# A change to a kernel

A Trainium2 kernel in Tile. Each change is traced through the code before it is run; then its result is given, and at the end why.

## The inputs

From the reference program:

~~~python
D_MODEL = 1024
BATCH = 1
SEQ = 1024
DEPTH = 2
DEC_BATCH = 8
DEC_SEQ = 4
PAST_LEN = 8192
PAGE_SIZE = 128
N_META = 16
N_EVEN = (DEPTH + 1) // 2
N_ODD = DEPTH // 2
D_SSM = D_MODEL // 2
SSM_GROUP = 16
N_SSM_GROUPS = D_SSM // SSM_GROUP
SSM_STATE = 64
D_SCONV = D_MODEL - D_SSM
SCONV_W = 3
D_IN_EVEN = D_SSM + 3 * D_SCONV
D_CONF = D_MODEL
CONF_W = 31
D_FF = ((8 * D_MODEL // 3 + 127) // 128) * 128
FFN_W = 3
EPS = 1e-6
kernel_name = 'hybrid_s5_shortconv_conformer_convffn_step'
_first_inputs = setup_inputs
_narrow_inputs = setup_inputs
~~~

The reference program's inputs, by name, type and shape:

~~~text
x_prompt: float32 [1, 1024, 1024]
x_sample: float32 [8, 4, 1024]
state_ssm_re: float32 [1, 8, 32, 64]
state_ssm_im: float32 [1, 8, 32, 64]
state_sconv: float32 [1, 8, 2, 512]
state_cconv: float32 [1, 8, 30, 1024]
state_ffn: float32 [2, 8, 2, 2816]
meta_tokens: float32 [16, 1024]
norm_mix: float32 [2, 1024]
norm_ffn: float32 [2, 1024]
norm_final: float32 [1024]
w_in_even: float32 [1, 1024, 2048]
ssm_lam_re: float32 [1, 32, 64]
ssm_lam_im: float32 [1, 32, 64]
ssm_log_dt: float32 [1, 32]
ssm_b_re: float32 [1, 32, 64, 16]
ssm_b_im: float32 [1, 32, 64, 16]
ssm_c_re: float32 [1, 32, 16, 64]
ssm_c_im: float32 [1, 32, 16, 64]
ssm_d: float32 [1, 512]
w_glu: float32 [1, 512, 512]
b_glu: float32 [1, 512]
w_sconv: float32 [1, 3, 512]
w_out_even: float32 [1, 1024, 1024]
w_conf_pw1: float32 [1, 1024, 2048]
b_conf_pw1: float32 [1, 2048]
w_conf_dw: float32 [1, 31, 1024]
conf_ln_g: float32 [1, 1024]
conf_ln_b: float32 [1, 1024]
w_conf_pw2: float32 [1, 1024, 1024]
b_conf_pw2: float32 [1, 1024]
w_ffn_up: float32 [2, 1024, 5632]
w_ffn_conv: float32 [2, 3, 2816]
w_ffn_down: float32 [2, 2816, 1024]
~~~

## The kernel

This version passes the check below.

~~~python
import math
from contextlib import ExitStack
import numpy as np
import concourse.bacc as bacc
import concourse.bass as bass
import concourse.tile as tile
from concourse import mybir
from concourse.bass_utils import run_bass_kernel_spmd
from concourse.masks import make_identity
F32 = mybir.dt.float32
F32R = mybir.dt.float32r
I32 = mybir.dt.int32
AF = mybir.ActivationFunctionType
ALU = mybir.AluOpType
PSUM = bass.MemoryType.PSUM
DRAM = bass.MemoryType.DRAM
P = 128
D = 1024
KT = D // P
NP_ = 1040
NS = 8
DS = 4
T = NP_ + NS * DS
T0 = (0, 512)
TN = (512, 560)
HP1 = NP_ - TN[0]
BLK = (((0, 512),), ((0, 280), (280, 280)))
CHK = {512: (128, 4), 560: (112, 5), 280: (70, 4)}
BOTH = (0, 1)
ORDER_U = ((0, 0), (1, 0), (2, 0), (0, 1), (1, 1), (2, 1), (3, 0), (3, 1))
FF = 2816
FT = FF // P
Q = 8
NC = NP_ // Q
G = 32
GP = G // 2
ST = 64
SI = 16
UC = NC + 2 * NS
YC = NC + NS
APAD = 2 + NP_ + NS * 6
EPS = 1e-6
PI = math.pi
W31 = 30
MUL, ADD, SUB = ALU.mult, ALU.add, ALU.subtract
NXT, NXH, NTT, NVT = 16, 32, 15, 8
WB = 3
SW = 584
def grp(lo, hi, n):
    return [list(range(f, f + n)) for f in range(lo, hi, n)]
GROUPS = (grp(0, 2, 2) + grp(2, FT, 4), grp(0, 20, 4) + grp(20, FT, 2))
def build(nc, tc, ctx, a):
    sm = ctx.enter_context(tc.tile_pool(name="sm", bufs=1))
    sl = ctx.enter_context(tc.tile_pool(name="sl", bufs=1))
    wp = ctx.enter_context(tc.tile_pool(name="wp", bufs=3))
    ps = ctx.enter_context(tc.tile_pool(name="ps", bufs=1, space=PSUM))
    dr = ctx.enter_context(tc.tile_pool(name="dr", bufs=1, space=DRAM))
    V, A, PL, PE, SY = nc.vector, nc.scalar, nc.gpsimd, nc.tensor, nc.sync
    COUNT = {"x": NXT, "xh": NXH, "t": NTT, "v": NVT}
    def slot(tag, name, shape, dt=F32):
        if isinstance(shape, int):
            shape = [P, TN[shape]]
        n = math.prod(shape[1:])
        assert n <= SW
        t = sl.tile([P, SW], dt, tag=tag, name=name, bufs=COUNT[tag])
        v = t[:shape[0], :n]
        if len(shape) > 2:
            n = " ".join(f"d{i}" for i in range(len(shape) - 1))
            v = v.rearrange(f"p ({n}) -> p {n}", **{f"d{i}": shape[i + 1] for i in range(len(shape) - 2)})
        return v
    def small(name, shape):
        return sm.tile(shape, F32, tag=name, name=name)
    def bank(name, tag="aux"):
        return ps.tile([P, 512], F32, tag=tag, name=name, bufs=2 if tag == "aux" else 6)
    def load(name, shape):
        t = small(name, shape)
        SY.dma_start(t, a[name])
        return t
    def tt(o, x, y, op, e=V):
        return e.tensor_tensor(o, x, y, op=op)
    def bc_(ap, n, shape):
        return ap.unsqueeze(n).to_broadcast(shape)
    state = dict(n=0)
    def weight(name, idx, e=None):
        raw = wp.tile([P, 1024], F32, tag="raw", name="raw", bufs=2)
        SY.dma_start(raw, a[name][idx])
        h = wp.tile([P, 1024], F32R, tag="wh", name="wh", bufs=WB)
        l = wp.tile([P, 1024], F32R, tag="wl", name="wl", bufs=WB)
        A.activation(h, raw, AF.Copy)
        if e is None:
            e = (V, PL)[state["n"] % 2]
            state["n"] += 1
        tt(l, raw, h.bitcast(F32), SUB, e)
        return h, l
    def dense(pairs, hf, blk=None):
        blk = blk or BLK[hf]
        banks = [bank("mm", "mm") for _ in blk]
        n = len(pairs)
        for k, (wh, wl, x) in enumerate(pairs):
            for i in range(3):
                xx = x[hf][1 if i == 1 else 0]
                for b, (t0, n_) in enumerate(blk):
                    PE.matmul(banks[b][:, :n_], wl if i == 2 else wh, xx[:, t0:t0 + n_],
                              start=(k == 0 and i == 0), stop=(k == n - 1 and i == 2))
        return banks
    def wslice(w, k):
        return w[0][:, k * P:(k + 1) * P], w[1][:, k * P:(k + 1) * P]
    def full_k(w, xs, hf):
        return dense([wslice(w, k) + (xs[k],) for k in range(KT)], hf)
    def split(src, name, hf, scale=None, tag="xh"):
        h = slot(tag, name + "h", hf, F32R)
        l = slot(tag, name + "l", hf, F32R)
        if scale is None:
            A.activation(h, src, AF.Copy)
            tt(l, src, h.bitcast(F32), SUB)
        else:
            A.activation(h, src, AF.Copy, scale=scale)
            V.scalar_tensor_tensor(l, src, scale, h.bitcast(F32), op0=MUL, op1=SUB)
        return h, l
    def evac(dst, banks, rs, hf):
        for b, (t0, n) in enumerate(BLK[hf]):
            mk = tt(dst[:, t0:t0 + n], banks[b][:, :n], rs[:, t0:t0 + n], MUL)
        return mk
    def ntok(hf):
        return TN[0] if hf == 0 else HP1
    def tick(*marks):
        if "fill" not in state:
            return
        with ExitStack() as st:
            for m in marks:
                st.enter_context(tc.issue_after(m.ins))
            for f in state["fill"]:
                f[2] += f[1]
                while f[2] >= 1:
                    f[2] -= 1
                    next(f[0], None)
    def fill(*gens):
        state["fill"] = [[g, r, 0.0] for g, r in gens]
    def drain():
        for f in state.pop("fill", ()):
            for _ in f[0]:
                pass
    class Norm:
        def __init__(self):
            self.acc = {}
        def add(self, x, hf, eng=PL):
            sq = slot("t", "sq", list(x.shape))
            A.activation(sq, x, AF.Square)
            if hf not in self.acc:
                self.acc[hf] = sq
            else:
                tt(self.acc[hf], self.acc[hf], sq, ADD, eng)
        def rstd(self, hf):
            return inv_std(self.acc.pop(hf))
    def inv_std(acc, tag="t"):
        w, n = CHK[acc.shape[1]]
        b = bank("nrm")
        for c in range(n):
            PE.matmul(b[:w, c:c + 1], acc[:, c * w:(c + 1) * w], ones[:, 0:1], start=True, stop=True)
        z = sm.tile([P, 4, 5], F32, tag="nrs", name="nrs", bufs=2)
        v, y, q, h = [z[:w, i, :n] for i in range(4)]
        V.tensor_scalar(v, b[:w, :n], EPS, None, op0=ADD)
        V.tensor_scalar(y.bitcast(I32), v.bitcast(I32), -0.5, 1597463007.0, op0=MUL, op1=ADD)
        V.tensor_scalar(h, v, -0.5, None, op0=MUL)
        for _ in range(3):
            tt(q, y, y, MUL)
            tt(q, q, h, MUL)
            V.scalar_tensor_tensor(y, q, 1.5, y, op0=ADD, op1=MUL)
        dg = slot(tag, "dg", [w, n, w])
        tt(dg, bc_(ident[:w, :w], 1, [w, n, w]), bc_(y, 2, [w, n, w]), MUL)
        r = slot(tag, "rstd", list(acc.shape))
        for c0 in range(0, n, 4):
            m = min(4, n - c0)
            b = bank("bcs")
            for c in range(m):
                PE.matmul(b[:, c * w:(c + 1) * w], one1[:w], dg[:, c0 + c], start=True, stop=True)
            A.activation(r[:, c0 * w:(c0 + m) * w], b[:, :m * w], AF.Copy)
        return r
    warm = small("warm", [P, 1])
    PL.memset(warm, 0.0)
    A.activation(warm, warm, AF.Copy)
    gam = load("gam", [P, 5, KT])
    wu = [weight("w_in", 0, V)]
    pk = slot("t", "pk", [P, 36, GP])
    npk = [0]
    def carve(n):
        npk[0] += n
        return pk[:, npk[0] - n:npk[0]]
    lpk = carve(3)
    lre, lim, ldt = [lpk[:, i] for i in range(3)]
    xs = [[None, None] for _ in range(KT)]
    xraw = [[None, None] for _ in range(KT)]
    for hf in BOTH:
        for k in range(KT):
            x = xraw[k][hf] = slot("x", "x", hf)
            SY.dma_start(x, a["x"][:, k, T0[hf]:T0[hf] + TN[hf]])
            if hf == 0 and k == 5:
                wu.append(weight("w_in", 1, V))
            if hf == 1 and k == 2:
                wu.append(weight("w_in", 2, PL))
        if hf == 0:
            SY.dma_start(lpk, a["lpk"])
    bcb, bcc = slot("t", "bcb", [P, 2, GP, SI]), slot("t", "bcc", [P, 2, GP, SI])
    SY.dma_start(bcb, a["bc"][:, 0:2])
    SY.dma_start(bcc, a["bc"][:, 2:4])
    h0 = load("h0", [P, 2, GP, NS])
    dmat = load("dmat", [32, GP])
    dmask = load("dmask", [32, SI])
    ident = small("ident", [P, P])
    make_identity(nc, ident)
    ones = small("ones", [P, P])
    PL.memset(ones, 1.0 / D)
    mult = small("mult", [P, 16])
    for n in range(8):
        PL.memset(mult[:, n:n + 1], float(8 - n))
        PL.memset(mult[:, 8 + n:9 + n], float(8 << n))
    one1 = small("one1", [P, P])
    PL.memset(one1, 1.0)
    scin = load("sconv_in", [P, 4, NS, 2])
    scw = load("w_sconv", [P, 4, 3])
    scout = small("scout", [P, 4, NS + 1, 2])
    zcar = small("zcar", [P, 4, 2])
    rstd = []
    def prepare(hf):
        for k in range(KT):
            x = xraw[k][hf]
            xs[k][hf] = split(x, "xn", hf, gam[:, 0, k:k + 1])
            sq = slot("t", "sq", hf) if hf == 0 else x
            if hf == 0:
                tt(sq, x, x, MUL, PL)
            else:
                A.activation(sq, x, AF.Square)
            if k:
                tt(acc, acc, sq, ADD, (V, PL)[hf])
            else:
                acc = sq
        rstd.append(inv_std(acc))
    pst = small("pst", [P, 2, GP])
    sst = small("sst", [P, 2, GP, NS])
    prepare(0)
    prepare(1)
    du = [dr.tile([P, Q, UC], F32, tag=f"du{q}", name=f"du{q}") for q in range(4)]
    dk = [dr.tile([32, 4, 240], F32, tag=f"dk{q}", name=f"dk{q}") for q in range(4)]
    dy = [dr.tile([P, 8, YC], F32, tag=f"dy{q}", name=f"dy{q}") for q in range(4)]
    db = [dr.tile([P, T], F32, tag=f"db{q}", name=f"db{q}") for q in range(4)]
    zz = slot("v", "zz", [32, 4, 240 - P])
    PL.memset(zz, 0.0)
    for q in range(4):
        SY.dma_start(dk[q][:, :, P:240], zz)
    def s5_const(q):
        g0 = 4 * q
        gs = slice(g0, g0 + 4)
        x1 = slot("v", "xv", [P, 4, Q, SI])
        vb = [slot("v", "vb", [P, 4, Q, SI]) for _ in range(2)]
        pr, pi = [bc_(pw[c][:, 1:9, gs].rearrange("p n g -> p g n"), 3, [P, 4, Q, SI]) for c in range(2)]
        br, bi = [bc_(bb[:, c, gs], 2, [P, 4, Q, SI]) for c in range(2)]
        tt(vb[0], pr, br, MUL)
        tt(x1, pi, bi, MUL)
        tt(vb[0], vb[0], x1, SUB)
        tt(vb[1], pr, bi, MUL)
        tt(x1, pi, br, MUL)
        tt(vb[1], vb[1], x1, ADD)
        ws = [slot("x", "ws", [P, 4, P]) for _ in range(2)]
        for c in range(2):
            b = bank("tr")
            for g in range(4):
                PE.transpose(b[:, g * P:(g + 1) * P], vb[c][:, g].rearrange("p r i -> p (r i)"), ident)
            A.activation(ws[c].rearrange("p g m -> p (g m)"), b, AF.Copy)
        et = [slot("x", "et", [P, 4, NC]) for _ in range(2)]
        x1 = slot("v", "xe", [P, 2, 4, NC // 2])
        ee = PL if q else V
        ee.memset(et[0][:, :, 0:1], 1.0)
        ee.memset(et[1][:, :, 0:1], 0.0)
        n, i = 1, 0
        while n < NC:
            m = min(n, NC - n)
            wr, wi = [bc_(t[:, 8 + i, gs], 2, [P, 4, m]) for t in (cosa, sina)]
            for o, (p, r) in enumerate(((wr, wi), (wi, wr))):
                eo, y = et[o][:, :, n:n + m], x1[:, o, :, 0:m]
                tt(eo, et[0][:, :, 0:m], p, MUL, ee)
                tt(y, et[1][:, :, 0:m], r, MUL, ee)
                tt(eo, eo, y, ADD if o else SUB, ee)
            n, i = n + m, i + 1
        x1 = slot("v", "x1", [P, 4, 9, SI])
        oc = [slot("x", "oc", [P, 4, 9, SI]) for _ in range(2)]
        pr, pi, ni = [bc_(t[:, :, gs].rearrange("p n g -> p g n"), 3, [P, 4, 9, SI]) for t in (pw[0], pw[1], npw)]
        cr, ci = [bc_(bcc[:, c, gs], 2, [P, 4, 9, SI]) for c in range(2)]
        tt(oc[0], pr, cr, MUL, PL)
        tt(x1, pi, ci, MUL, PL)
        tt(oc[0], oc[0], x1, SUB, PL)
        tt(oc[1], pr, ci, MUL, PL)
        tt(x1, ni, cr, MUL, PL)
        tt(oc[1], x1, oc[1], SUB, PL)
        kp = slot("v", "kp", [32, 4, P])
        b = bank("kt")
        for g in range(4):
            for c in range(2):
                PE.matmul(b[0:32, g * P:(g + 1) * P], bd[c][:, g0 + g],
                          oc[c][:, g, 1:9].rearrange("p n o -> p (n o)"), start=(c == 0), stop=(c == 1))
        A.activation(kp, b[0:32].rearrange("p (g n) -> p g n", g=4), AF.Copy)
        tt(kp[:, :, 112:128], kp[:, :, 112:128], dm[:, g0:g0 + 4], ADD)
        SY.dma_start(dk[q][:, :, 0:P], kp)
        return ws, oc, et
    def cj(t, hf, b):
        t0, n = BLK[hf][b]
        n = min(n, ntok(hf) - t0)
        return t[:, t0:t0 + n].rearrange("p (c j) -> p c j", j=Q), (T0[hf] + t0) // Q, n // Q
    def sj(t, o=HP1):
        return t[:, o:o + NS * DS].rearrange("p (s j) -> p s j", j=DS)
    SB = HP1 - BLK[1][1][0]
    ups = {}
    def u_tile(q, hf):
        if hf == 0:
            ups[q] = [slot("t", "up", [P, 4, UC]) for _ in range(2)]
            PL.memset(ups[q][0][:, :, 0:NS], 0.0)
            PL.memset(ups[q][1][:, :, NS + NC:], 0.0)
        up = ups[q]
        if q == len(wu):
            wu.append(weight("w_in", q))
        banks = full_k(wu[q], xs, hf)
        for b in range(len(BLK[hf])):
            r, c0, n = cj(rstd[hf], hf, b)
            v = banks[b][:, :n * Q].rearrange("p (c j) -> p c j", j=Q)
            for jh in range(2):
                js = slice(4 * jh, 4 * jh + 4)
                tt(up[jh][:, :, NS + c0:NS + c0 + n].rearrange("p j c -> p c j"), v[:, :, js], r[:, :, js], MUL)
        if hf == 1:
            s, rs = sj(banks[1], SB), sj(rstd[1])
            tt(up[1][:, :, 0:NS].rearrange("p j c -> p c j"), s, rs, MUL)
            tt(up[0][:, :, NS + NC:].rearrange("p j c -> p c j"), s, rs, MUL)
            for jh in range(2):
                SY.dma_start(du[q][:, 4 * jh:4 * jh + 4], up[jh])
    def s5_main(q, cst):
        ws, oc, et = cst
        gs = slice(4 * q, 4 * q + 4)
        u = [slot("x", "u", [P, 4, UC]) for _ in range(2)]
        for g in range(8):
            SY.dma_start(u[g // 4][:, g % 4], du[q][g * SI:(g + 1) * SI].rearrange("i j c -> j i c"))
        s = [slot("x", "ss", [P, 4, YC]) for _ in range(2)]
        for c in range(2):
            for gg in range(2):
                b = bank("s")
                bv = b[:, :2 * YC].rearrange("p (g n) -> p g n", g=2)
                for g in range(2):
                    for g2 in range(2):
                        PE.matmul(bv[g2 * ST:(g2 + 1) * ST, g], ws[c][:, 2 * gg + g, g2 * ST:(g2 + 1) * ST],
                                  u[gg][:, 2 * g + g2, 0:YC], start=True, stop=True)
                A.activation(s[c][:, 2 * gg:2 * gg + 2], bv, AF.Copy)
        hp = [slot("v", "hp", [P, 4, YC]) for _ in range(2)]
        for c in range(2):
            PL.memset(hp[c][:, :, 0:1], 0.0)
        x1 = slot("v", "xr", [P, 4, NC])
        er, ei = et
        sp = [t[:, :, NS:] for t in s]
        hv = [t[:, :, 1:1 + NC] for t in hp]
        tt(hv[0], er, sp[0], MUL)
        tt(x1, ei, sp[1], MUL)
        tt(hv[0], hv[0], x1, ADD)
        tt(hv[1], er, sp[1], MUL)
        tt(x1, ei, sp[0], MUL)
        tt(hv[1], hv[1], x1, SUB)
        for c in range(2):
            for g in range(4):
                V.tensor_tensor_scan(sp[c][:, g], rho[:, 4 * q + g:4 * q + g + 1].to_broadcast([P, NC]),
                                     hv[c][:, g], 0.0, op0=MUL, op1=ADD)
        tt(hv[0], er, sp[0], MUL)
        tt(x1, ei, sp[1], MUL)
        tt(hv[0], hv[0], x1, SUB)
        tt(hv[1], er, sp[1], MUL)
        tt(x1, ei, sp[0], MUL)
        tt(hv[1], hv[1], x1, ADD)
        for c in range(2):
            A.activation(pst[:, c, gs].unsqueeze(2), hp[c][:, :, NC:NC + 1], AF.Copy)
            A.activation(hp[c][:, :, NC:], h0[:, c, gs], AF.Copy)
            tt(sst[:, c, gs], sst[:, c, gs], s[c][:, :, 0:NS], ADD)
        tm = [slot("v", "tm", [P, 4, P]) for _ in range(2)]
        for g in range(8):
            gp, g2 = divmod(g, 2)
            src = dk[q][g2 * SI:(g2 + 1) * SI, gp]
            win = bass.AP(src.tensor, src.offset, [[SI, Q], [src.ap[0][0], SI], [1, P]])
            SY.dma_start(tm[g // 4][:, g % 4], win)
        for gg in range(2):
            y = slot("v", "y", [P, 4, YC])
            for g2 in range(2):
                hs = slice(g2 * ST, (g2 + 1) * ST)
                b = bank("y")
                bv = b[:, :2 * YC].rearrange("p (g n) -> p g n", g=2)
                for i in range(2):
                    gp = 2 * gg + i
                    PE.matmul(bv[:, i], tm[gg][:, 2 * i + g2], u[gg][:, 2 * i + g2, NS:], start=True, stop=False)
                    for c in range(2):
                        PE.matmul(bv[:, i], oc[c][hs, gp, 0:8].rearrange("p n o -> p (n o)"), hp[c][hs, gp],
                                  start=False, stop=(c == 1))
                A.activation(y[:, g2:4:2], bv, AF.Gelu_apprx_tanh)
            SY.dma_start(dy[q][:, 4 * gg:4 * gg + 4], y)
    def conv3(dst, src, w, n):
        A.activation(dst[:, :n], src[:, 0:n], AF.Copy, scale=w[:, 0:1])
        for k in (1, 2):
            mk = V.scalar_tensor_tensor(dst[:, :n], src[:, k:k + n], w[:, k:k + 1], dst[:, :n], op0=MUL, op1=ADD)
        return mk
    def s6(t, n):
        return t[:, n:n + 6 * NS].rearrange("p (s j) -> p s j", j=6)
    def last2(t, n):
        return t[:, n - 6:n + 6 * NS].rearrange("p (s j) -> p s j", j=6)[:, :, 4:6]
    zc = {}
    def z_gate(i, hf, wx, wc):
        xb, gc = slot("t", "xb", hf), slot("t", "gc", hf)
        evac(xb, full_k(wx, xs, hf), rstd[hf], hf)
        evac(gc, full_k(wc, xs, hf), rstd[hf], hf)
        n = ntok(hf)
        tp = slot("t", "tp", [P, 2 + n + (6 * NS if hf else 0)])
        if hf == 0:
            PL.memset(tp[:, 0:2], 0.0)
        else:
            PL.tensor_copy(tp[:, 0:2], zcar[:, i])
            PL.tensor_copy(s6(tp, 2 + n)[:, :, 0:2], scin[:, i])
            tt(s6(tp, 2 + n)[:, :, 2:6], sj(xb), sj(gc), MUL)
        tt(tp[:, 2:2 + n], xb[:, :n], gc[:, :n], MUL)
        if hf:
            PL.tensor_copy(scout[:, i], last2(tp, 2 + n))
        else:
            PL.tensor_copy(zcar[:, i], tp[:, n:n + 2])
        c = slot("t", "c", [P, n + (2 + 6 * NS if hf else 0)])
        conv3(c, tp, scw[:, i], n + (6 * NS if hf else 0))
        zc[i, hf] = c
    def z_out(i, hf, wb):
        n, c = ntok(hf), zc.pop((i, hf))
        g = slot("t", "gb", hf)
        evac(g, full_k(wb, xs, hf), rstd[hf], hf)
        tt(g[:, :n], g[:, :n], c[:, :n], MUL)
        if hf:
            tt(sj(g), sj(g), s6(c, 2 + n)[:, :, 0:4], MUL)
        SY.dma_start(db[i][:, T0[hf]:T0[hf] + TN[hf]], g)
    def z_tiles(i, halves):
        wx, wc = weight("w_in", 4 + i), weight("w_in", 12 + i)
        for hf in halves:
            z_gate(i, hf, wx, wc)
        wb = weight("w_in", 8 + i)
        for hf in halves:
            z_out(i, hf, wb)
    for q, hf in ORDER_U:
        u_tile(q, hf)
    dt, are, aim, mag, em1, kk, xx = [carve(1)[:, 0] for _ in range(7)]
    ki = small("ki", [P, GP]).bitcast(I32)
    MAGIC = 12582912.0
    def nearest(o, x, f):
        V.tensor_scalar(o, x, f, MAGIC, op0=MUL, op1=ADD)
        V.tensor_scalar(o, o, MAGIC, None, op0=SUB)
    def reduce_(x, k, c, bits):
        c1 = math.floor(c * 2 ** bits) / 2 ** bits
        c2 = math.floor((c - c1) * 2 ** (2 * bits)) / 2 ** (2 * bits)
        for part in (c1, c2, c - c1 - c2):
            V.scalar_tensor_tensor(x, k, -part, x, op0=MUL, op1=ADD)
    def series(o, x, n):
        V.tensor_scalar(o, x, 1.0 / math.factorial(n), None, op0=MUL)
        for i in range(n - 1, 0, -1):
            V.scalar_tensor_tensor(o, o, 1.0 / math.factorial(i), x, op0=ADD, op1=MUL)
    V.tensor_scalar(xx, ldt, -87.0, 88.0, op0=ALU.max, op1=ALU.min)
    nearest(kk, xx, 1.0 / math.log(2.0))
    reduce_(xx, kk, math.log(2.0), 10)
    series(dt, xx, 8)
    V.tensor_scalar(ki, kk, 127.0, 8388608.0, op0=ADD, op1=MUL)
    V.scalar_tensor_tensor(dt, dt, 1.0, ki.bitcast(F32), op0=ADD, op1=MUL)
    tt(are, lre, dt, MUL)
    tt(aim, lim, dt, MUL)
    V.tensor_scalar(xx, are, -88.0, 1.0 / 128, op0=ALU.max, op1=MUL)
    series(em1, xx, 8)
    for _ in range(7):
        V.scalar_tensor_tensor(em1, em1, 2.0, em1, op0=ADD, op1=MUL)
    V.tensor_scalar(mag, em1, 1.0, None, op0=ADD)
    nearest(kk, aim, 1.0 / (2 * PI))
    reduce_(aim, kk, 2 * PI, 8)
    ang = slot("t", "ang", [P, 2, 16, GP])
    an, ak = ang[:, 0], ang[:, 1]
    tt(an, bc_(aim, 1, [P, 16, GP]), bc_(mult, 2, [P, 16, GP]), MUL)
    nearest(ak, an, 1.0 / (2 * PI))
    reduce_(an, ak, 2 * PI, 8)
    V.tensor_scalar(an, an, 3.1415925, -3.1415925, op0=ALU.min, op1=ALU.max)
    trig = slot("t", "trig", [P, 2, 16, GP])
    cosa, sina = trig[:, 0], trig[:, 1]
    A.activation(sina, an, AF.Sin)
    A.activation(ak, an, AF.Sin, scale=0.5)
    V.scalar_tensor_tensor(ak, ak, -2.0, ak, op0=MUL, op1=MUL)
    V.tensor_scalar(cosa, ak, 1.0, None, op0=ADD)
    cm1 = ak[:, 7]
    pk2 = slot("t", "pk2", [P, 36, GP])
    pw = [pk2[:, 0:9], pk2[:, 9:18]]
    npw, mp = pk2[:, 18:27], pk2[:, 27:35]
    V.tensor_scalar(mp[:, 7], mag, 1.0, None, op0=MUL)
    tt(mp[:, 6], mag, mag, MUL)
    tt(mp[:, 4:6], mp[:, 6:8], bc_(mp[:, 6], 1, [P, 2, GP]), MUL)
    tt(mp[:, 0:4], mp[:, 4:8], bc_(mp[:, 4], 1, [P, 4, GP]), MUL)
    rho = mp[:, 0]
    PL.memset(pw[0][:, 8], 1.0)
    PL.memset(pw[1][:, 8], 0.0)
    tt(pw[0][:, 0:8], mp, cosa[:, 0:8], MUL)
    tt(pw[1][:, 0:8], mp, sina[:, 0:8], MUL)
    V.tensor_scalar(npw, pw[1], -1.0, None, op0=MUL)
    t1 = carve(4)
    nre = carve(1)[:, 0]
    tt(nre, em1, cosa[:, 7], MUL)
    tt(nre, nre, cm1, ADD)
    nim = pw[1][:, 7]
    tt(t1[:, 0], lre, lre, MUL)
    tt(t1[:, 1], lim, lim, MUL)
    tt(t1[:, 0], t1[:, 0], t1[:, 1], ADD)
    V.reciprocal(t1[:, 0], t1[:, 0])
    ff = carve(2)
    tt(t1[:, 1], nre, lre, MUL)
    tt(t1[:, 2], nim, lim, MUL)
    tt(t1[:, 1], t1[:, 1], t1[:, 2], ADD)
    tt(ff[:, 0], t1[:, 1], t1[:, 0], MUL)
    tt(t1[:, 1], nim, lre, MUL)
    tt(t1[:, 2], nre, lim, MUL)
    tt(t1[:, 1], t1[:, 1], t1[:, 2], SUB)
    tt(ff[:, 1], t1[:, 1], t1[:, 0], MUL)
    bb, bt = slot("t", "bb", [P, 2, GP, SI]), slot("t", "bt", [P, 2, GP, SI])
    fr, fi = [bc_(ff[:, c], 2, [P, GP, SI]) for c in range(2)]
    tt(bt[:, 0], bcb[:, 0], fr, MUL)
    tt(bt[:, 1], bcb[:, 1], fi, MUL)
    tt(bb[:, 0], bt[:, 0], bt[:, 1], SUB)
    tt(bt[:, 0], bcb[:, 1], fr, MUL)
    tt(bt[:, 1], bcb[:, 0], fi, MUL)
    tt(bb[:, 1], bt[:, 0], bt[:, 1], ADD)
    bd = [slot("t", "bd", [P, GP, 2 * SI]) for _ in range(2)]
    for c in range(2):
        PL.memset(bd[c], 0.0)
        for g2 in range(2):
            hp = slice(g2 * ST, (g2 + 1) * ST)
            PL.tensor_copy(bd[c][hp, :, g2 * SI:(g2 + 1) * SI], bb[hp, c])
    dm = small("dm", [32, GP, SI])
    tt(dm, bc_(dmat, 2, [32, GP, SI]), bc_(dmask, 1, [32, GP, SI]), MUL, PL)
    p4r, p4i = [bc_(pw[c][:, 4], 2, [P, GP, NS]) for c in range(2)]
    hm = slot("v", "hm", [P, 2, GP, NS])
    for c in range(2):
        tt(sst[:, c], p4r, h0[:, c], MUL, PL)
        tt(hm[:, c], p4i, h0[:, 1 - c], MUL, PL)
        tt(sst[:, c], sst[:, c], hm[:, c], ADD if c else SUB, PL)
    cst = [s5_const(0), s5_const(1)]
    s5_main(0, cst[0])
    z_tiles(0, BOTH)
    s5_main(1, cst[1])
    cst.append(s5_const(2))
    z_tiles(1, BOTH)
    s5_main(2, cst[2])
    cst.append(s5_const(3))
    s5_main(3, cst[3])
    for hf in BOTH:
        for i in (2, 3):
            z_tiles(i, (hf,))
    SY.dma_start(a["o_pst"], pst)
    SY.dma_start(a["o_sst"], sst)
    SY.dma_start(a["o_sconv"], scout)
    def residual(get_pairs, done, xres, halves, bias=None, blk=None):
        for m in range(KT):
            pairs = get_pairs(m)
            for hf in halves:
                bl = blk or BLK[hf]
                banks = dense(pairs, hf, bl)
                x = xres[m][hf]
                for b, (t0, n) in enumerate(bl):
                    o = x[:, t0:t0 + n]
                    if bias is None:
                        mk = tt(o, banks[b][:, :n], o, ADD)
                    else:
                        mk = V.scalar_tensor_tensor(o, banks[b][:, :n], bias[:, m:m + 1], o, op0=ADD, op1=ADD)
                if done:
                    done(m, x[:, bl[0][0]:t0 + n], hf)
            tick(mk)
    xres = [[None, None] for _ in range(KT)]
    ybs = [[None, None] for _ in range(4)]
    def pairs_out(part, src):
        cur = {}
        def get(m):
            u, r = divmod(m, 2)
            if u not in cur:
                cur[u] = weight("w_out", part * 4 + u)
            return [wslice(cur[u], 4 * r + k) + (src[k],) for k in range(4)]
        return get
    for hf in BOTH:
        for i in range(4):
            yb = slot("t", "yb", hf)
            SY.dma_start(yb, db[i][:, T0[hf]:T0[hf] + TN[hf]])
            ybs[i][hf] = split(yb, "ybs", hf)
        for m in range(KT):
            x = xres[m][hf] = slot("x", "xr", hf)
            SY.dma_start(x, a["x"][:, m, T0[hf]:T0[hf] + TN[hf]])
        residual(pairs_out(0, ybs), None, xres, (hf,))
    bglu = load("b_glu", [P, 4])
    def views(yt, t, hf):
        c0, n = T0[hf] // Q, ntok(hf) // Q
        r = []
        for jh in range(2):
            o = t[:, :n * Q].rearrange("p (c j) -> p c j", j=Q)[:, :, 4 * jh:4 * jh + 4]
            r.append((yt[jh][:, :, c0:c0 + n].rearrange("p j c -> p c j"), o))
        if hf == 1:
            r.append((yt[0][:, :, NC:].rearrange("p j s -> p s j"), sj(t)))
        return r
    yat, yal = [], []
    for q in range(4):
        yt = []
        for jh in range(2):
            ya = slot("v", "ya", [P, 4, YC])
            for j in range(4):
                jj = 7 - (4 * jh + j)
                SY.dma_start(ya[:, j], dy[q][jj * SI:(jj + 1) * SI].rearrange("o g c -> g o c"))
            yt.append(ya)
        yat.append(yt)
        yal.append([None, None])
    for hf in BOTH:
        for q in range(4):
            h, l = slot("xh", "yah", hf, F32R), slot("xh", "yal", hf, F32R)
            for src, o in views(yat[q], h, hf):
                A.activation(o, src, AF.Copy)
            for (src, o), (_, hh) in zip(views(yat[q], l, hf), views(yat[q], h, hf)):
                tt(o, src, hh.bitcast(F32), SUB)
            yal[q][hf] = (h, l)
    wg = [weight("w_glu", m2) for m2 in range(2)]
    yfs = [[None, None] for _ in range(4)]
    for hf in BOTH:
        sgs = []
        for mi in range(4):
            banks = dense([wslice(wg[mi // 2], (mi % 2) * 4 + k) + (yal[k],) for k in range(4)], hf)
            sg = slot("t", "sg", hf)
            for b, (t0, n) in enumerate(BLK[hf]):
                A.activation(sg[:, t0:t0 + n], banks[b][:, :n], AF.Sigmoid, bias=bglu[:, mi:mi + 1])
            for src, o in views(yat[mi], sg, hf):
                tt(o, src, o, MUL)
            sgs.append(sg)
        for mi in range(4):
            yfs[mi][hf] = split(sgs[mi], "yf", hf)
    def next_norm(gi):
        nm = Norm()
        xs = [[None, None] for _ in range(KT)]
        def done(m, x, hf):
            xs[m][hf] = split(x, "xn", hf, gam[:, gi, m:m + 1])
            nm.add(x, hf)
        return nm, xs, done
    nm, xs0, done = next_norm(2)
    residual(pairs_out(1, yfs), done, xres, BOTH)
    rs0 = [nm.rstd(hf) for hf in BOTH]
    class FFN:
        def __init__(self, layer, xs, rs):
            self.layer, self.xs, self.rs = layer, xs, rs
            self.fw = sm.tile([P, FT, 3], F32, tag="fw", name="fw")
            SY.dma_start(self.fw, a["w_fconv"][layer])
            self.fin = sm.tile([P, FT, NS, 2], F32, tag="fin", name="fin")
            SY.dma_start(self.fin, a["ffn_in"][layer])
            self.fout = sm.tile([P, FT, NS + 1, 2], F32, tag="fout", name="fout")
            self.carry = sm.tile([P, FT, 2], F32, tag="carry", name="carry")
        def up(self, f, hf):
            rs, fw, n = self.rs[hf], self.fw[:, f], ntok(hf)
            o = 2 + n
            banks = full_k(weight("w_up", (self.layer * FT + f) * 2), self.xs, hf)
            ap = slot("t", "ap", [P, o + (6 * NS if hf else 0)])
            if hf == 0:
                PL.memset(ap[:, 0:2], 0.0)
            else:
                PL.tensor_copy(ap[:, 0:2], self.carry[:, f])
                PL.tensor_copy(s6(ap, o)[:, :, 0:2], self.fin[:, f])
            for b, (t0, nb) in enumerate(BLK[hf]):
                nb = min(nb, n - t0)
                tt(ap[:, 2 + t0:2 + t0 + nb], banks[b][:, :nb], rs[:, t0:t0 + nb], MUL)
            if hf:
                tt(s6(ap, o)[:, :, 2:6], sj(banks[1], SB), sj(rs), MUL)
                PL.tensor_copy(self.fout[:, f], last2(ap, o))
            else:
                PL.tensor_copy(self.carry[:, f], ap[:, n:n + 2])
            nc_ = n + (6 * NS if hf else 0)
            c = slot("t", "c", [P, nc_ + 2])
            mk = conv3(c, ap, fw, nc_)
            tick(mk)
            s = slot("t", "s", hf)
            A.activation(s[:, :n], c[:, :n], AF.Silu)
            if hf:
                A.activation(sj(s), s6(c, o)[:, :, 0:4], AF.Silu)
            banks = full_k(weight("w_up", (self.layer * FT + f) * 2 + 1), self.xs, hf)
            g = slot("t", "g", hf)
            mk = evac(g, banks, rs, hf)
            tick(mk)
            tt(s, s, g, MUL, PL)
            return {hf: split(s, "h", hf, tag="t")}
        def down(self, fs, hs, hf, done, tail=None):
            n, cur = len(fs), {}
            def get(m):
                u, r = divmod(m * n, KT)
                if u not in cur:
                    cur[u] = weight("w_down", self.layer * FT + fs[0] + u)
                return [wslice(cur[u], r + i) + (hs[i],) for i in range(n)]
            if not tail:
                return residual(get, done, xres, (hf,))
            for b in BLK[hf]:
                residual(get, done, xres, (hf,), blk=(b,))
                tail(hf, *b)
        def run(self, hf, done=None, tail=None):
            groups = GROUPS[self.layer]
            hs = [self.up(f, hf) for f in groups[0]]
            for i, fs in enumerate(groups):
                more = i + 1 < len(groups)
                nxt = [self.up(groups[i + 1][0], hf)] if more else []
                self.down(fs, hs, hf, *((None, None) if more else (done, tail)))
                if more:
                    nxt += [self.up(f, hf) for f in groups[i + 1][1:]]
                hs = nxt
        def finish(self):
            SY.dma_start(a["o_ffn"][self.layer], self.fout)
    f0 = FFN(0, xs0, rs0)
    nm1, xs1, done1 = next_norm(1)
    rs1 = [None, None]
    f0.run(0, done1)
    rs1[0] = nm1.rstd(0)
    bp1 = load("b_pw1", [P, 2, KT])
    cw = load("w_dw", [P, KT, 31])
    lng, lnb = load("ln_g", [P, KT]), load("ln_b", [P, KT])
    bp2 = load("b_pw2", [P, KT])
    vps = [[None, None] for _ in range(KT)]
    vss = [None] * KT
    vcar = small("vcar", [P, KT, W31])
    def pw1(hf):
        for i in range(KT):
            sg = slot("t", "sg", hf)
            evac(sg, full_k(weight("w_pw1", KT + i), xs1, hf), rs1[hf], hf)
            A.activation(sg, sg, AF.Sigmoid, bias=bp1[:, 1, i:i + 1])
            aa = slot("t", "aa", hf)
            evac(aa, full_k(weight("w_pw1", i), xs1, hf), rs1[hf], hf)
            n = ntok(hf)
            vp = slot("v", "vp", [P, W31 + n])
            vps[i][hf] = vp
            if hf == 0:
                PL.memset(vp[:, 0:W31], 0.0)
            else:
                PL.tensor_copy(vp[:, 0:W31], vcar[:, i])
            b = bp1[:, 0, i:i + 1]
            V.scalar_tensor_tensor(vp[:, W31:], aa[:, :n], b, sg[:, :n], op0=ADD, op1=MUL)
            if hf == 0:
                PL.tensor_copy(vcar[:, i], vp[:, n:])
            else:
                if i % 2 == 0:
                    vss[i:i + 2] = [v for v in [slot("t", "vs", [P, 2, NS, W31 + DS])] for _ in range(2)]
                vs = vss[i] = vss[i][:, i % 2]
                SY.dma_start(vs[:, :, 0:W31], a["cconv_in"][:, i])
                V.scalar_tensor_tensor(vs[:, :, W31:], sj(aa), b, sj(sg), op0=ADD, op1=MUL)
                SY.dma_start(a["o_cp"][:, i], vp[:, HP1:])
                SY.dma_start(a["o_cs"][:, i], vs[:, :, DS:])
    def conv_tile(i, hf, cts, on_pool):
        c = slot("xh", "cv", hf)
        cts[i] = c
        n = ntok(hf)
        vp = vps[i][hf]
        for k in range(31):
            w = cw[:, i, k:k + 1]
            if on_pool:
                t = c if k == 0 else slot("xh", "cp", hf)
                A.activation(t[:, :n], vp[:, k:k + n], AF.Copy, scale=w)
                if k:
                    tt(c[:, :n], c[:, :n], t[:, :n], ADD, PL)
            elif k == 0:
                V.tensor_scalar(c[:, :n], vp[:, 0:n], w, None, op0=MUL)
            else:
                V.scalar_tensor_tensor(c[:, :n], vp[:, k:k + n], w, c[:, :n], op0=MUL, op1=ADD)
            yield
        if hf == 1:
            for s0 in (0, 4):
                win = slot("xh", "win", [P, 4, DS, 31])
                for j in range(DS):
                    tt(win[:, :, j], vss[i][:, s0:s0 + 4, j:j + 31], bc_(cw[:, i], 1, [P, 4, 31]), MUL,
                       V if on_pool else PL)
                V.tensor_reduce(sj(c)[:, s0:s0 + 4], win, axis=mybir.AxisListType.X, op=ADD)
            yield
    def lnorm(cts, out, hf):
        def mean(ts):
            acc = slot("xh", "lacc", hf)
            tt(acc, ts[0], ts[1], ADD, PL)
            for t in ts[2:]:
                tt(acc, acc, t, ADD, PL)
            r = []
            for t0, n in BLK[hf]:
                b = bank("mu")
                PE.matmul(b[:, :n], ones, acc[:, t0:t0 + n], start=True, stop=True)
                r.append(b)
            return r
        mu = mean(cts)
        mus = slot("xh", "mus", hf)
        for b, (t0, n) in enumerate(BLK[hf]):
            A.activation(mus[:, t0:t0 + n], mu[b][:, :n], AF.Copy)
        acc = None
        for i in range(KT):
            tt(cts[i], cts[i], mus, SUB)
            sq = slot("xh", "sq", hf)
            A.activation(sq, cts[i], AF.Square)
            if acc is None:
                acc = sq
            else:
                tt(acc, acc, sq, ADD, PL)
            yield
        lr = inv_std(acc, "xh")
        for i in range(KT):
            tt(cts[i], cts[i], lr, MUL, PL)
            A.activation(cts[i], cts[i], AF.Silu, scale=lng[:, i:i + 1], bias=lnb[:, i:i + 1])
            out.append(cts[i])
            yield
    def convs(hf, out):
        cts = [None] * KT
        own = ((0, 1, 3, 4, 6, 7), (2, 5))
        def chain(on_pool):
            for i in own[on_pool]:
                yield from conv_tile(i, hf, cts, on_pool)
        gv, gp = chain(0), chain(1)
        def both():
            yield from gv
            for _ in gp:
                pass
            yield from lnorm(cts, out, hf)
        ticks = 82
        fill((both(), 230 / ticks), (gp, 75 / ticks))
    def pw2(hf, ct, done):
        cs = [split(c, "cs", hf) for c in ct]
        def pairs_pw2(m):
            w = weight("w_pw2", m)
            return [wslice(w, k) + ({hf: cs[k]},) for k in range(KT)]
        residual(pairs_pw2, done, xres, (hf,), bp2)
    csA, csB = [], []
    pw1(0)
    convs(0, csA)
    f0.run(1, done1)
    rs1[1] = nm1.rstd(1)
    f0.finish()
    drain()
    pw1(1)
    nm2, xs2, done2 = next_norm(3)
    pw2(0, csA, done2)
    rs2 = [nm2.rstd(0), None]
    f1 = FFN(1, xs2, rs2)
    nm4 = Norm()
    def last(m, x, hf):
        nm4.add(x, hf, (PL, V)[hf])
        A.activation(x, x, AF.Copy, scale=gam[:, 4, m:m + 1])
    def final(hf, t0, n):
        r = nm4.rstd(hf)
        for m in range(KT):
            x = xres[m][hf][:, t0:t0 + n]
            tt(x, x, r, MUL, PL if m % 3 == 2 else V)
            SY.dma_start(a["o_y"][:, m, T0[hf] + t0:T0[hf] + t0 + n], x)
    convs(1, csB)
    f1.run(0, last)
    drain()
    pw2(1, csB, done2)
    rs2[1] = nm2.rstd(1)
    final(0, 0, TN[0])
    f1.run(1, last, final)
    f1.finish()
def tiles(w):
    w = np.asarray(w)
    k, m = w.shape
    return np.ascontiguousarray(w.reshape(k // P, P, m // P, P).transpose(2, 1, 0, 3)).reshape(m // P, P, -1)
def pairs(v):
    v = np.asarray(v)
    v = v.reshape((G // 2, 2 * ST) + v.shape[2:])
    return np.ascontiguousarray(np.moveaxis(v, 1, 0))
_OUTS = {
    "o_y": (P, KT, T), "o_pst": (P, 2, G // 2), "o_sst": (P, 2, G // 2, NS), "o_sconv": (P, 4, NS + 1, 2),
    "o_cp": (P, KT, 30), "o_cs": (P, KT, NS, 30), "o_ffn": (2, P, FT, NS + 1, 2),
}
def layout(i):
    i = {k: np.asarray(v) for k, v in i.items()}
    d = {}
    x = np.concatenate([i["meta_tokens"], i["x_prompt"][0], i["x_sample"].reshape(-1, D)], 0)
    d["x"] = np.ascontiguousarray(x.T.reshape(KT, P, T).transpose(1, 0, 2))
    g = np.stack([i["norm_mix"][0], i["norm_mix"][1], i["norm_ffn"][0], i["norm_ffn"][1], i["norm_final"]])
    d["gam"] = np.ascontiguousarray(g.reshape(5, KT, P).transpose(2, 0, 1))
    d["lpk"] = np.ascontiguousarray(np.stack([
        pairs(i["ssm_lam_re"][0]), pairs(i["ssm_lam_im"][0]),
        pairs(np.repeat(i["ssm_log_dt"][0][:, None], ST, 1))], 1))
    d["bc"] = np.ascontiguousarray(np.stack([
        pairs(i["ssm_b_re"][0]), pairs(i["ssm_b_im"][0]),
        pairs(i["ssm_c_re"][0].transpose(0, 2, 1)), pairs(i["ssm_c_im"][0].transpose(0, 2, 1))], 1))
    d["dmat"] = np.ascontiguousarray(i["ssm_d"][0].reshape(G // 2, 32).T)
    d["dmask"] = np.tile(np.eye(SI, dtype=np.float32), (2, 1))
    d["h0"] = np.ascontiguousarray(np.stack([
        pairs(i["state_ssm_re"][0].transpose(1, 2, 0)), pairs(i["state_ssm_im"][0].transpose(1, 2, 0))], 1))
    d["w_in"] = tiles(i["w_in_even"][0])
    d["sconv_in"] = np.ascontiguousarray(i["state_sconv"][0].reshape(NS, 2, 4, P).transpose(3, 2, 0, 1))
    d["w_sconv"] = np.ascontiguousarray(i["w_sconv"][0].reshape(3, 4, P).transpose(2, 1, 0))
    d["w_glu"] = np.ascontiguousarray(tiles(i["w_glu"][0]).reshape(2, 2, P, 512).transpose(0, 2, 1, 3)).reshape(2, P, 1024)
    d["b_glu"] = np.ascontiguousarray(i["b_glu"][0].reshape(4, P).T)
    wo = i["w_out_even"][0]
    wo = tiles(np.concatenate([wo[512:], wo[:512]], 0)).reshape(4, 2, P, 2, 4, P)
    d["w_out"] = np.ascontiguousarray(wo.transpose(3, 0, 2, 1, 4, 5)).reshape(8, P, 1024)
    wu = i["w_ffn_up"].reshape(2, KT, P, 2, FT, P).transpose(0, 4, 3, 2, 1, 5)
    d["w_up"] = np.ascontiguousarray(wu).reshape(2 * FT * 2, P, 1024)
    wd = i["w_ffn_down"].reshape(2, FT, P, KT, P)
    dn = np.empty((2, FT, P, 1024), wd.dtype)
    for l in range(2):
        for fs in GROUPS[l]:
            n, f = len(fs), fs[0]
            u = wd[l, f:f + n].reshape(n, P, n, KT // n, P).transpose(2, 1, 3, 0, 4)
            dn[l, f:f + n] = u.reshape(n, P, 1024)
    d["w_down"] = dn.reshape(2 * FT, P, 1024)
    d["w_fconv"] = np.ascontiguousarray(i["w_ffn_conv"].reshape(2, 3, FT, P).transpose(0, 3, 2, 1))
    d["ffn_in"] = np.ascontiguousarray(i["state_ffn"].reshape(2, NS, 2, FT, P).transpose(0, 4, 3, 1, 2))
    d["w_pw1"] = tiles(i["w_conf_pw1"][0])
    d["b_pw1"] = np.ascontiguousarray(i["b_conf_pw1"][0].reshape(2, KT, P).transpose(2, 0, 1))
    d["w_dw"] = np.ascontiguousarray(i["w_conf_dw"][0].reshape(31, KT, P).transpose(2, 1, 0))
    for n, s in (("ln_g", "conf_ln_g"), ("ln_b", "conf_ln_b"), ("b_pw2", "b_conf_pw2")):
        d[n] = np.ascontiguousarray(i[s][0].reshape(KT, P).T)
    d["w_pw2"] = tiles(i["w_conf_pw2"][0])
    d["cconv_in"] = np.ascontiguousarray(i["state_cconv"][0].reshape(NS, 30, KT, P).transpose(3, 2, 0, 1))
    return d
def kernel(**inputs):
    d = layout(inputs)
    nc = bacc.Bacc("TRN2", target_bir_lowering=False, num_devices=1)
    a = {k: nc.dram_tensor(k, v.shape, mybir.dt.from_np(v.dtype), kind="ExternalInput").ap() for k, v in d.items()}
    for k, s in _OUTS.items():
        a[k] = nc.dram_tensor(k, s, F32, kind="ExternalOutput").ap()
    with tile.TileContext(nc, schedule_with_timeline_sim=True) as tc, ExitStack() as ctx:
        build(nc, tc, ctx, a)
    r = run_bass_kernel_spmd(nc, [d], core_ids=[0]).results[0]
    y = r["o_y"].transpose(1, 0, 2).reshape(D, T).T
    y_p = np.ascontiguousarray(y[16:NP_])[None]
    y_s = np.ascontiguousarray(y[NP_:]).reshape(NS, DS, D)
    ps_ = r["o_pst"].transpose(1, 2, 0).reshape(2, 1, 1, G, ST)
    ss_ = r["o_sst"].transpose(1, 3, 2, 0).reshape(2, 1, NS, G, ST)
    sc = r["o_sconv"].transpose(2, 3, 1, 0).reshape(NS + 1, 2, 512)
    cp = r["o_cp"].transpose(2, 1, 0).reshape(1, 1, 30, D)
    cs = r["o_cs"].transpose(2, 3, 1, 0).reshape(1, NS, 30, D)
    fo = r["o_ffn"].transpose(0, 3, 4, 2, 1).reshape(2, NS + 1, 2, FF)
    c = np.ascontiguousarray
    return (y_p, y_s, c(ps_[0]), c(ps_[1]), c(sc[None, 0:1]), c(cp), c(fo[:, 0:1]),
            c(ss_[0]), c(ss_[1]), c(sc[None, 1:]), c(cs), c(fo[:, 1:]))
~~~

## The check

Each version is built for the chip and then run in the instruction-level simulator with its race detector on. The run must end, and the outputs must be finite and agree with the reference within bounds. A version can fail by a data race, a semaphore race, a deadlock, NaN or inf, wrong values, a read of memory that it has not written, or a refusal by the build. The simulator fills memory that was never written with NaN and refuses most reads of bytes that still belong to an earlier tile. Tile gives a tile its slot at its first write; tiles of one tag take their slots in the order in which the code first writes them, while other ready work may be reordered; a deadlock over slots is found when the kernel is built.

## Change 1, to the kernel above

~~~diff
--- before.py
+++ after.py
@@ -48,7 +48,7 @@
 SW = 584
 def grp(lo, hi, n):
     return [list(range(f, f + n)) for f in range(lo, hi, n)]
-GROUPS = (grp(0, 2, 2) + grp(2, FT, 4), grp(0, 20, 4) + grp(20, FT, 2))
+GROUPS = grp(0, 2, 2) + grp(2, FT, 4)
 def build(nc, tc, ctx, a):
     sm = ctx.enter_context(tc.tile_pool(name="sm", bufs=1))
     sl = ctx.enter_context(tc.tile_pool(name="sl", bufs=1))
@@ -693,7 +693,7 @@
                 residual(get, done, xres, (hf,), blk=(b,))
                 tail(hf, *b)
         def run(self, hf, done=None, tail=None):
-            groups = GROUPS[self.layer]
+            groups = GROUPS
             hs = [self.up(f, hf) for f in groups[0]]
             for i, fs in enumerate(groups):
                 more = i + 1 < len(groups)
@@ -891,7 +891,7 @@
     wd = i["w_ffn_down"].reshape(2, FT, P, KT, P)
     dn = np.empty((2, FT, P, 1024), wd.dtype)
     for l in range(2):
-        for fs in GROUPS[l]:
+        for fs in GROUPS:
             n, f = len(fs), fs[0]
             u = wd[l, f:f + n].reshape(n, P, n, KT // n, P).transpose(2, 1, 3, 0, 4)
             dn[l, f:f + n] = u.reshape(n, P, 1024)
~~~

### Trace

1. Hunks in order.
 - Hunk 1: `GROUPS` turns from a pair of lists into one list, `grp(0, 2, 2) + grp(2, FT, 4)`.
 - Hunk 2: `FFN.run` takes `groups = GROUPS` for either layer. This touches the order of `up`, the size n that `down` sees, and through it tags `wh`, `wl`, `raw`, `t` and `mm`.
 - Hunk 3: `layout` packs `w_down` with the same list for both l.

2. List values. `grp(0, 2, 2)` is [[0,1]]. `grp(2, 22, 4)` starts at 2, 6, 10, 14, 18, giving five groups up to [18,19,20,21]. All 22 tiles are covered once. Layer 0 is unchanged. Layer 1 used to be five groups of 4 and then [20,21]; now it starts with [0,1] and ends with a group of 4.

3. Does the host packing still match the device? For n=4, `u` has shape (4, P, 4, 2, P), transposed to (m-block, row, m within block, f, col), so unit u holds m = 2u and 2u+1 with four slices each. In `down`, `divmod(m * 4, 8)` gives u = m//2 and r = 0 or 4. For n=2, u = m//4 and r = 0, 2, 4, 6. Both sides iterate the same list, and `fs[0] + u` stays inside the group. Values agree, and the index tops out at 22 + 18 + 3 = 43 of 44.

4. Does tag `t` (15 slots) run over in layer 1? Four hidden tiles take 8 slots (h and l each). The next group's first `up` adds 2 plus working tiles, in the middle groups just as before. In the last group `nxt` is empty, so 8 hidden slots stand beside a square accumulator, a second square, `dg` and `rstd`: about 12. That fits within `NTT = 15`.

5. Do the fill generators depend on the grouping? Ticks per run: two per `up` (44) and 8 per `down` for six groups (48). The number of groups is still six, so the count stands. `drain()` finishes whatever is left.

6. The tail path. Only `f1.run(1, last, final)` passes a tail. There `down` runs `for b in BLK[hf]: residual(get, done, xres, (hf,), blk=(b,))`, and BLK[1] has two blocks, (0,280) and (280,280). `cur` is made once, before that loop, so the second block reuses the weight tiles of the first.
 - Old last group, n=2: u is 0 or 1, so two `wh` and two `wl` tiles stay live through both blocks, under `WB = 3`.
 - New last group, n=4: u runs 0, 0, 1, 1, 2, 2, 3, 3 for m = 0..7, so four tiles per tag are wanted.

7. Trace of block 0. m=0 loads cur[0], m=2 loads cur[1], m=4 loads cur[2]; the three `wh` slots are now held by these (earlier weights have had their last readers). m=6 calls `weight("w_down", 22 + 18 + 3)`, whose `A.activation(h, raw, AF.Copy)` is the first write of a fourth `wh` tile. It needs one slot to be released. Release waits for all accessors, and cur[0] is still read by block 1 at m=0 and m=1, cur[1] at m=2 and 3, cur[2] at m=4 and 5. None can be freed in block 0.

8. Could the scheduler break this by running block 1's m=0 matmuls early, since they are independent work on columns 280..559? Their output is a `bank("mm", "mm")` tile, with six slots. Tiles of one tag are first written in code order, and the banks for block 0, m=6 and m=7 come before block 1's m=0 bank. The block 0, m=6 bank is first written by a matmul whose stationary operand is `wslice(cur[3], 0)`, the very tile that has no slot. So block 1's first bank cannot be opened before it.

9. The cycle therefore is: cur[3] waits for the release of cur[0]; that release waits for block 1's m=0 and m=1 matmuls; those wait for the m=6 bank of block 0; that waits for cur[3]. Spare `mm` banks do not help, as the order and not the count holds them. `raw` with 2 buffers plays no part, since its readers are only the copy and the subtraction.

10. Do the other `down` calls share this? `if not tail: return residual(...)` goes over m once with both blocks inside `dense`, so cur[0] is finished after m=1 and four units pass through three slots. f0 and `f1.run(0, last)` are clear.

11. Weighing. Packing, indices and `t` space hold. The one fault is at the last group of layer 1, second half: four weights kept live against `WB = 3`, independent of timing. The build is expected to find the slot cycle before any value is computed, so the forecast is a deadlock.

Verdict before the run: it deadlocks (chance of passing: 4 in 100).

### Result

The version deadlocked.

~~~text
DeadlockException: Deadlock detected!
Tile wh_21502 (needed by I-21504, InstActivation from kernel.py::89) is waiting for a slot of tag 'wh' (without tag= or offset=, a tile's tag is its name) of pool 'wp' (bufs=3); all of that tag's slots are held by wh_21377, wh_21418, wh_21460.
If the tiles on a line above must be live at the same time, raise bufs= for their tag or give some of them another tag.
  line 915, in kernel: with tile.TileContext(nc, schedule_with_timeline_sim=True) as tc, ExitStack() as ctx:
~~~

## Trying a fix

Steps 6 to 9 found it. The message's `wh_21502`, written by I-21504 at kernel.py::89, is the fourth `w_down` unit; `wh_21377`, `wh_21418` and `wh_21460` fill `bufs=3` and await block 1. A repair must end each unit's use within its block.

~~~diff
--- before.py
+++ after.py
@@ -691,4 +691,5 @@
                 return residual(get, done, xres, (hf,))
             for b in BLK[hf]:
+                cur.clear()
                 residual(get, done, xres, (hf,), blk=(b,))
                 tail(hf, *b)
~~~

`cur.clear()` makes `get` load four fresh units per block, so cur[0] has its last reader at m=1 of the same block and the fourth unit takes its slot. The shared list and the `w_down` packing stay, and no space is added. In tag `t`, eight hidden tiles with an accumulator, squares, `dg` and `rstd` stay under 15. The remaining risk is a changed schedule around the extra loads and the output DMAs, which is small. Chance of passing: 92 in 100.

The patched version passed the check.

The pass confirms that ending each unit's use within its block removes the slot cycle; the patched version was not run on a chip. The patch cures the fault for the check and keeps the shared list. It gives up sharing the last group's weights between the two blocks: four units are loaded twice. The sentence that a repair must end each unit's use within its block was too strict. A fourth slot per weight tag would also break this cycle if SBUF has room for it, and so would a shared list ending in `grp(20, FT, 2)`; no run tested either.

## Why change 1 failed

The rule is the stated one for Tile: a slot comes free only after its tile's last use, and tiles of one tag are first written in code order. So a group walked twice through one `cur` needs as many slots per weight tag as it has units. Before the change the only group that took the `tail` path was `[20, 21]`, whose two units fit `WB = 3`.

On a chip. The build stops while the instructions are being ordered, so no program exists and nothing reaches a chip.

The trace in hindsight. The forecast was right, and step 7 decided it. Steps 8 and 9 closed the escape through early matmuls of the second block. Recounted: six groups either way; the 92 ticks of step 5 hold for a run without a tail (the tail run calls `tick` 8 times more, with no fill set), highest index 22 + 18 + 3 = 43. The result settles that `wh` is the tag on which the build stops. The patched version differs only by `cur.clear()`, so it keeps the new groups; its pass also settles the doubts of steps 3 and 4 in the simulator, namely the packing of `w_down` and the space in tag `t`.

To carry over. When a change alters the group size of a loop that caches tiles in a dict across two passes, count the distinct cached tiles of the largest group that takes the two-pass path against the tag's `bufs`.
